# RetNet retention layer and gated MLP over prefill and decode rows

A Trainium2 kernel in Tile, and a series of changes to it. Each change is traced through the code, then its result is given.

The kernel runs a retention layer and then a gated MLP over 1024 sequence tokens and 8 decode rows. Matmul operands are split into high and low F32R parts, and `mm3` adds three products of them in PSUM. Weights arrive by DMA from `sp`, are split by `act`, `dve` and `pool`, and most MLP input products use a seven-product scheme over 2 by 2 blocks. Large working tiles share the slots of tag "s" and PSUM tiles share the 8 banks of tag "ps"; tracked accesses to each tile order the engines, while `later` and `run_later` push chosen work to a later step. Two `OutProj` passes each add a residual and apply a layer norm.

## The inputs

The reference program's inputs, by name, type and shape:

~~~text
x_prompt: float32 [1, 1024, 1024]
x_sample: float32 [8, 1, 1024]
state_ret: float32 [1, 8, 4, 256, 512]
ln_gain: float32 [2, 1024]
ln_bias: float32 [2, 1024]
w_in_ret: float32 [1, 1024, 6144]
gn_gain_ret: float32 [1, 2048]
w_out_ret: float32 [1, 2048, 1024]
w_in_mlp: float32 [1, 1024, 6144]
ln_gain_mlp: float32 [1, 2048]
ln_bias_mlp: float32 [1, 2048]
w_spatial: float32 [1, 8, 128, 128]
b_spatial: float32 [1, 8, 128]
w_out_mlp: float32 [1, 2048, 1024]
~~~

## The kernel

This version passes the check below. Parts that the changes do not touch are left out, as marked.

~~~python
import math
from contextlib import ExitStack
import numpy as np
import concourse.bass as bass
import concourse.tile as tile
from concourse import mybir
from concourse._compat import with_exitstack
from concourse.masks import make_identity
F32 = mybir.dt.float32
F32R = mybir.dt.float32r
AF = mybir.ActivationFunctionType
ALU = mybir.AluOpType
PSUM = bass.MemoryType.PSUM
DRAM = bass.MemoryType.DRAM
D = 1024
SEQ = 1024
NB = 8
T = SEQ + NB
H = 4
DV = 512
KT = 8
TB = SEQ // 128
CH = 256
NCH = SEQ // CH
GR = 8
MW = 2048
PAST = 8192
ALPHA = 4.0 ** 0.25
EPS = 1e-5
CW = 344
HT = T // 2
NSLOT = 48
GAMMA = [1.0 - 2.0 ** (-5.0 - h) for h in range(H)]
@with_exitstack
def retnet_gmlp_step(ctx: ExitStack, tc: tile.TileContext, a, o):
    nc = tc.nc
    act, dve, pool, pe, sp = nc.scalar, nc.vector, nc.gpsimd, nc.tensor, nc.sync
    ctx.enter_context(tc.manual_schedule())
    const = ctx.enter_context(tc.tile_pool(name="const", bufs=1))
    big = ctx.enter_context(tc.tile_pool(name="big", bufs=NSLOT))
    small = ctx.enter_context(tc.tile_pool(name="small", bufs=2))
    psp = ctx.enter_context(tc.tile_pool(name="psp", bufs=8, space=PSUM))
    dram = ctx.enter_context(tc.tile_pool(name="dram", bufs=1, space=DRAM))
    def S(name, shape=(128, T), dt=F32):
        return big.tile(list(shape), dt, tag="s", name=name)
    def PS(name):
        return psp.tile([128, 512], F32, tag="ps", name=name)
    def f(ap):
        return ap.bitcast(F32)
    def mm(out, lhs, rhs, start, stop, skip=False):
        pe.matmul(out, lhs, rhs, start=start, stop=stop, skip_group_check=skip)
    def mm3(out, lh, ll, rh, rl, start, stop, skip=False):
        mm(out, lh, rh, start, False, skip)
        mm(out, lh, rl, False, False, skip)
        mm(out, ll, rh, False, stop, skip)
    ident = const.tile([128, 128], F32, name="ident")
    make_identity(nc, ident)
    warm = psp.tile([128, 512], F32, tag="ps", name="warm")
    for _ in range(8):
        pe.transpose(warm[:, :128], ident, ident)
    mhalf = const.tile([128, 8], F32, name="mhalf")
    pool.memset(mhalf, -0.5)
    gneg = const.tile([128, 2 * H], F32, name="gneg")
    epsg = const.tile([128, 2 * H], F32, name="epsg")
    gng = const.tile([128, 16], F32, name="gng")
    bsp = const.tile([128, GR], F32, name="bsp")
    w00 = const.tile([NB, GR], F32, name="w00")
    b00 = const.tile([NB, GR], F32, name="b00")
    xd = const.tile([128, KT, 16], F32R, name="xd")
    yd = const.tile([128, 16, 16], F32R, name="yd")
    gd = const.tile([128, 16, NB], F32, name="gd")
    ydT = const.tile([128, 16, NB], F32, name="ydT")
    qd_dec = const.tile([128, H, 2, NB], F32, name="qd_dec")
    kd_dec = const.tile([128, H, 2, NB], F32, name="kd_dec")
    onehot = const.tile([128, NB * NB], F32R, name="onehot")
    pool.memset(f(onehot), 0.0)
    pool.memset(f(onehot)[:, 0:NB * NB:NB + 1], 1.0)
    mdT = const.tile([128, 16, NB], F32, name="mdT")
    vst = const.tile([128, TB, GR, 6], F32, name="vst")
    vmv = const.tile([128, TB, 2], F32, name="vmv")
    vrs = const.tile([128, TB], F32, name="vrs")
    qk_s = [dram.tile([128, 4, SEQ], F32, name=f"qk_s{h}") for h in range(H)]
    v_s = [dram.tile([128, TB, DV], F32, name=f"v_s{h}") for h in range(H)]
    g_s = [dram.tile([128, 4, SEQ], F32, name=f"g_s{h}") for h in range(H)]
    vd_s = [dram.tile([NB, DV], F32, name=f"vd_s{h}") for h in range(H)]
    x1_s = dram.tile([TB, 128, D], F32, name="x1_s")
    x1d_s = dram.tile([NB, D], F32, name="x1d_s")
    gv_s = [dram.tile([128, TB, 256], F32, name=f"gv_s{g}") for g in range(GR)]
    y_s = [dram.tile([128, 4, SEQ], F32, name=f"y_s{q}") for q in range(4)]
    raw, W = {}, {}
    NP = a["w"].shape[0]
    def wload(p):
        if p >= NP:
            return
        for half in range(2):
            wload_half(p, half)
    def wload_half(p, half):
        t = S(f"wr{p}_{half}", (128, 1024))
        sp.dma_start(t, a["w"][p, half])
        raw.setdefault(p, []).append(t)
    def wsplit(p, part, eng=dve):
        if p >= NP:
            return
        half, lo = divmod(part, 2)
        src = raw[p][half]
        if lo == 0:
            t = S(f"wh{p}_{half}", (128, 1024), F32R)
            act.copy(t, src)
            W.setdefault(p, []).append([t])
        else:
            t = S(f"wl{p}_{half}", (128, 1024), F32R)
            eng.tensor_tensor(t, src, f(W[p][half][0]), ALU.subtract)
            W[p][half].append(t)
    HOLD_LOAD, HOLD_SPLIT = (24, 25, 31, 32, 33, 63), (24, 31, 32, 63)
    PAIRS = (2, 6, 10, 14)
    later = []
    def run_later():
        todo, later[:] = later[:], []
        for fn in todo:
            fn()
# ... lines 121 to 145 left out
    def wk(p, kt, n_kt_half, cols):
        half, k = divmod(kt, n_kt_half)
        hh, ll = W[p][half]
        return hh[:, k * cols:(k + 1) * cols], ll[:, k * cols:(k + 1) * cols]
    def fm_piece(p, xh, xl, evac, kt_outer=False, per_group=None):
        def one(ps, kt, blk, c):
            wh, wl = wk(p, kt, 4, 256)
            wh, wl = wh[:, blk * 128:blk * 128 + 128], wl[:, blk * 128:blk * 128 + 128]
            sl = slice(c * CW, (c + 1) * CW)
            mm3(ps[:, :CW], wh, wl, xh[kt][:, sl], xl[kt][:, sl], kt == 0, kt == KT - 1)
# ... lines 156 to 165 left out
        for c in range(3):
# ... lines 167 to 175 left out
            evac(c, pss[0], pss[1])
    def tm_piece(p, xh, xl, xdec, evac, evac_dec, hook=None):
        n = 512 if p in PAIRS else 256
        def wt(kt):
            return wk(p + kt // 4, kt % 4, 2, 512) if p in PAIRS else wk(p, kt, 4, 256)
# ... lines 181 to 196 left out
    def dec_fold(ps, n, name, then):
        t16 = small.tile([16, 512], F32, tag="t16", bufs=1, name=f"t16{name}")
        t8 = small.tile([NB, 512], F32, tag="t8", bufs=1, name=f"t8{name}")
        r8 = small.tile([NB, 512], F32, tag="r8", name=f"r8{name}")
        act.copy(t16[:, :n], ps[:16, :n])
        act.dma_start(t8[:, :n], t16[8:16, :n])
        def add():
            dve.tensor_tensor(r8[:, :n], t16[:8, :n], t8[:, :n], ALU.add)
            then(r8)
        later.append(add)
    def rstd_of(var, eps, np_, n, name):
        t = small.tile([128, 8], F32, tag="rs_t", name=f"rst{name}")
        r = small.tile([128, 8], F32, tag="rs_r", name=f"rsr{name}")
# ... lines 210 to 218 left out
    def cuts(n, k):
        return [slice(i * (n // k), (i + 1) * (n // k)) for i in range(k)]
# ... lines 221 to 223 left out
    def xload(kt, k=1):
        xr[kt] = S(f"xr{kt}")
        for cs in cuts(T, k):
            sp.dma_start(xr[kt][:, cs], a["xT"][kt][:, cs])
    def w0load(kt):
        cs = slice(kt * 256, (kt + 1) * 256)
        sp.dma_start(w0[:, cs], a["w"][0, 0][:, cs])
    def w0split(kt):
        cs = slice(kt * 256, (kt + 1) * 256)
        act.copy(w0h[:, cs], w0[:, cs])
        dve.tensor_tensor(w0l[:, cs], w0[:, cs], f(w0h[:, cs]), ALU.subtract)
# ... lines 235 to 269 left out
    def rotary(p, h, is_k):
        st = {}
        def evac(c, p1, p2):
            if c == 0:
                st["o"] = (S(f"ro{p}_0"), S(f"ro{p}_1"))
# ... lines 275 to 295 left out
    def v_evac(p, h):
# ... lines 297 to 304 left out
        def dec(ps):
            dec_fold(ps, DV, f"v{p}", lambda r: sp.dma_start(vd_s[h], r))
        return evac, dec
    def g_evac(p, h, part):
        st = {}
        def evac(c, p1, p2):
            if c == 0:
                st["t"] = (S(f"g{p}_0"), S(f"g{p}_1"))
# ... lines 313 to 321 left out
    NU = H * NB
# ... lines 323 to 375 left out
    def dec_norm(h):
        st = small.tile([128, 2, 6], F32, tag="st", bufs=4, name=f"dst{h}")
        mv = small.tile([128, 2, 2], F32, tag="mv", bufs=3, name=f"dmv{h}")
# ... lines 379 to 382 left out
        def norm():
            r = small.tile([NB, 512], F32, tag="r8", name=f"don{h}")
            dve.tensor_scalar(r, ps, mv[:NB, 0, 0:1], rs[:NB, 0:1], ALU.subtract, ALU.mult)
            later.append(lambda: later.append(lambda: dec_y(h, r)))
# ... lines 387 to 394 left out
    def dec_gate():
        dve.tensor_tensor(ydT, ydT, gd, ALU.mult)
        dve.tensor_copy(yd[:, :, 0:8], ydT)
        dve.tensor_tensor(yd[:, :, 8:16], ydT, f(yd[:, :, 0:8]), ALU.subtract)
    yT, RC = {}, {}
    NS = H * NCH
    R = [dict() for _ in range(NS + 3)]
# ... lines 402 to 484 left out
    def r_inner(n):
# ... lines 486 to 489 left out
        for ib in range(2):
            for jb in range(ib + 1):
                cs = slice((ib + jb) * 128, (ib + jb + 1) * 128)
                vs = slice(jb * DV, (jb + 1) * DV)
                mm3(r["o"][ib], phl[:, 0, cs], phl[:, 1, cs], vh[:, vs], vl[:, vs], jb == 0, c == 0 and jb == ib)
    def r_cross(n):
        r = R[n]
        if n % NCH == 0:
# ... lines 498 to 503 left out
    def r_stat(n):
        if n < 0:
            return
        h, c = divmod(n, NCH)
        r = R[n]
        st = small.tile([128, 2, 6], F32, tag="st", bufs=4, name=f"st{n}")
        mv = small.tile([128, 2, 2], F32, tag="mv", bufs=3, name=f"mv{n}")
        for ib in range(2):
            dve.bn_stats(st[:, ib, :], r["o"][ib])
        for ib in range(2):
            dve.bn_aggr(mv[:, ib, :], st[:, ib, :])
        r["mv"], r["rs"] = mv, rstd_of(mv[:, :, 1], epsg[:, 2 * h:2 * h + 2], 128, 2, f"n{n}")
    def r_on(n):
        if n < 0:
            return
        r = R[n]
        rs = r["rs"]
        nb = small.tile([128, 2], F32, tag="nb", name=f"nb{n}")
        dve.scalar_tensor_tensor(nb, r["mv"][:, :, 0], -1.0, rs[:, 0:2], ALU.mult, ALU.mult)
        on = S(f"on{n}", (128, 2, DV))
        for ib in range(2):
            act.activation(on[:, ib, :], r["o"][ib], AF.Identity, bias=nb[:, ib:ib + 1], scale=rs[:, ib:ib + 1])
        r["on"] = on
    def r_y(n):
        if n < 0:
            return
        h, c = divmod(n, NCH)
        r = R[n]
        on = r["on"]
        yT[h, c] = S(f"yT{h}_{c}", (128, 4, CH))
        for ep in range(2):
            ps = PS(f"y{n}_{ep}")
            for e in range(2):
                for ib in range(2):
                    pe.transpose(ps[:, e * CH + ib * 128:e * CH + (ib + 1) * 128],
                                 on[:, ib, (2 * ep + e) * 128:(2 * ep + e + 1) * 128], ident)
            for e in range(2):
                eb = 4 * h + 2 * ep + e
                dve.scalar_tensor_tensor(yT[eb // 4, c][:, eb % 4, :], ps[:, e * CH:(e + 1) * CH],
                                         gng[:, eb:eb + 1], r["g"][:, 2 * ep + e, :], ALU.mult, ALU.mult)
        r.clear()
    class OutProj:
        def __init__(self, p0, ysrc, yload, ydec, xres, xdres, layer):
            self.p0, self.ysrc, self.yload, self.ydec = p0, ysrc, yload, ydec
            self.xres, self.xdres, self.layer = xres, xdres, layer
            self.st = {}
            self.pre, self.yhl, self.dps, self.L = {}, {}, [], {}
        def ysplit(self, q, t2):
            if q > 3:
                return
            src = self.ysrc(q, t2)
            hh = S(f"yh{self.p0}_{q}_{t2}", (128, 4, 256), F32R)
            ll = S(f"yl{self.p0}_{q}_{t2}", (128, 4, 256), F32R)
            act.copy(hh, src)
            (pool if t2 % 2 else dve).tensor_tensor(ll, src, f(hh), ALU.subtract)
            self.yhl[q, t2] = (hh, ll)
        def pre_load(self, tb):
            if tb < TB:
                t = self.pre[tb] = S(f"pre{self.p0}_{tb}", (128, D))
                sp.dma_start(t, self.xres[tb * 128:(tb + 1) * 128, :])
            elif tb == TB:
                t = self.pre[tb] = S(f"pred{self.p0}", (NB, D))
                sp.dma_start(t, self.xdres)
        def group(self, q, n, tb):
            pp = self.p0 + 2 * q + n
            ps = PS(f"op{pp}_{tb}")
            hh, ll = self.yhl[q, tb // 2]
            sl = slice((tb % 2) * 128, (tb % 2) * 128 + 128)
            for k in range(4):
                wh, wl = wk(pp, k, 2, 512)
                mm3(ps, hh[:, k, sl], ll[:, k, sl], wh, wl, k == 0, k == 3)
            dst = self.pre[tb][:, n * 512:(n + 1) * 512]
            if q == 0:
                dve.scalar_tensor_tensor(dst, dst, ALPHA, ps, ALU.mult, ALU.add)
            else:
                dve.tensor_tensor(dst, dst, ps, ALU.add)
            if q == 3:
                self.ln_half(tb, n)
        def dec_group(self, q, n):
            pp = self.p0 + 2 * q + n
            for k in range(4):
                wh, wl = wk(pp, k, 2, 512)
                lhs = self.ydec[:, 4 * q + k, :]
                mm(self.dps[n][:16, :], lhs, wh, q == 0 and k == 0, False)
                mm(self.dps[n][:16, :], lhs, wl, False, q == 3 and k == 3)
        def dec_pre(self, n):
            dst = self.pre[TB][:, n * 512:(n + 1) * 512]
            dec_fold(self.dps[n], 512, f"pd{self.p0}_{n}",
                     lambda r: dve.scalar_tensor_tensor(dst, dst, ALPHA, r, ALU.mult, ALU.add))
        def ln_half(self, tb, i):
            np_ = NB if tb == TB else 128
            if i == 0:
                self.st[tb] = small.tile([128, 2, 6], F32, tag="st", bufs=4, name=f"lst{self.p0}_{tb}")
            dve.bn_stats(self.st[tb][:np_, i, :], self.pre[tb][:, i * 512:(i + 1) * 512])
        def ln_stats(self, tb):
            np_ = NB if tb == TB else 128
            st = self.st.pop(tb)
            mv = small.tile([128, 2, 2], F32, tag="mv", bufs=3, name=f"lmv{self.p0}_{tb}")[:, 0]
            dve.bn_aggr(mv[:np_], st[:np_])
            self.L[tb] = mv, rstd_of(mv[:np_, 1:2], EPS, np_, 1, f"l{self.p0}_{tb}")
        def ln_apply(self, tb, fin, cuts=1):
            np_ = NB if tb == TB else 128
            t, gain, bias = self.pre[tb], self.gain[:np_], self.bias[:np_]
            mv, rs = self.L[tb]
            n = D // cuts
            cut = [slice(i * n, (i + 1) * n) for i in range(cuts)]
            for cs in cut:
                dve.scalar_tensor_tensor(t[:, cs], t[:, cs], mv[:np_, 0:1], gain[:, cs], ALU.subtract, ALU.mult)
            for cs in cut:
                act.activation(t[:, cs], t[:, cs], AF.Copy, scale=rs[:np_, 0:1])
            def add(eng):
                for cs in cut:
                    eng.tensor_tensor(t[:, cs], t[:, cs], bias[:, cs], ALU.add)
                    fin(tb, t, cs)
            return add
        def run(self, fin, extra, last, early=None):
            p0 = self.p0
            self.dps = [PS(f"pd{p0}_{n}") for n in range(2)]
            for q in range(3):
                for n in range(2):
                    for tb in range(TB):
                        stream_step(p0 + 2 * q + n, tb)
                        if q == 0 and n == 0:
                            self.pre_load(tb + 2)
                        if n == 1 and q < 3:
                            if tb == 0:
                                self.yload(q + 1, 0)
# ... lines 631 to 643 left out
            self.group(3, 0, 0)
            wsplit(p0 + 7, 0)
            wsplit(p0 + 7, 1)
            self.group(3, 0, 1)
            wsplit(p0 + 7, 2)
            wsplit(p0 + 7, 3)
            run_later()
            self.dec_group(3, 0)
            self.dec_pre(0)
            pend = []
            for tb in range(TB):
                if tb + 2 < TB:
                    self.group(3, 0, tb + 2)
                self.group(3, 1, tb)
                self.ln_stats(tb)
                while pend:
                    pend.pop(0)(pool)
                extra(tb)
                if not last:
                    self.ln_apply(tb, fin)(pool)
                elif tb < TB - 2:
                    pend.append(self.ln_apply(tb, fin))
                elif tb == TB - 1:
                    add = self.ln_apply(tb - 1, fin)
                    self.ln_apply(tb, fin, 2)(dve)
                    add(pool)
                run_later()
                if tb == 0:
                    self.dec_group(3, 1)
                    self.dec_pre(1)
                if tb == 2:
                    for i in range(2):
                        self.ln_half(TB, i)
                    self.ln_stats(TB)
                if tb == 3:
                    self.ln_apply(TB, fin)(pool)
    x1 = {"pend": []}
    x1d = const.tile([128, KT, 16], F32R, name="x1d")
    def fin_b(tb, t, cs):
        sp.dma_start(x1_s[tb] if tb < TB else x1d_s, t)
        x1["pend"].append((tb, t))
    X, XR = {}, {}
    def x_cells(d, key, name, dt):
        d[key] = [S(f"{name}_{kp}", (128, 2, HT), dt) for kp in range(2)]
        return d[key]
    def x_op(key, kt, sl):
        hh, ll = X[key]
        return hh[kt // 2][:, kt % 2, sl], ll[kt // 2][:, kt % 2, sl]
    def x1_half(i):
        for j in range(2):
            x_cells(XR, (i, j), f"x1r{i}{j}", F32)
            X[f"a{i}{j}"] = [[S(f"x1{n}{i}{j}_{kp}", (128, 2, HT), F32R) for kp in range(2)] for n in "hl"]
    def x1_transpose():
        tb, t = x1["pend"].pop(0)
        if tb in (0, 4):
            x1_half(tb // 4)
        if tb == TB:
            ps = PS("xtd")
            for k in range(KT):
                pe.transpose(ps[:, k * NB:(k + 1) * NB], t[:, k * 128:(k + 1) * 128], ident[:NB, :NB])
            pk = ps[:, :KT * NB].rearrange("p (k t) -> p k t", k=KT)
            xdr = x1["d"] = small.tile([128, KT, NB], F32, tag="xdr", bufs=1, name="xdr")
            act.copy(xdr, pk)
            act.copy(x1d[:, :, 0:8], pk)
            dve.tensor_tensor(x1d[:, :, 8:16], pk, f(x1d[:, :, 0:8]), ALU.subtract)
            return
        i, col = tb // 4, (tb % 4) * 128
        sl = slice(col, col + 128)
        for j in range(2):
            ps = PS(f"xt{tb}_{j}")
            for k in range(4):
                pe.transpose(ps[:, k * 128:(k + 1) * 128], t[:, (j * 4 + k) * 128:(j * 4 + k + 1) * 128], ident)
            hh, ll = X[f"a{i}{j}"]
            for kp in range(2):
                p2 = ps[:, kp * 256:kp * 256 + 256].rearrange("p (k t) -> p k t", k=2)
                act.copy(hh[kp][:, :, sl], p2)
                dve.tensor_tensor(ll[kp][:, :, sl], p2, f(hh[kp][:, :, sl]), ALU.subtract)
                if i == 0:
                    act.copy(XR[i, j][kp][:, :, sl], p2)
    def x1_dec(i):
        sl, ds = slice(HT - 4, HT), slice(4 * i, 4 * i + 4)
        for j in range(2):
            for kp in range(2):
                k2 = slice(4 * j + 2 * kp, 4 * j + 2 * kp + 2)
                hh, ll = X[f"a{i}{j}"]
                pool.tensor_copy(hh[kp][:, :, sl], f(x1d[:, k2, ds]))
                pool.tensor_copy(ll[kp][:, :, sl], f(x1d[:, k2, 8 + 4 * i:12 + 4 * i]))
                if i == 0:
                    pool.tensor_copy(XR[i, j][kp][:, :, sl], x1["d"][:, k2, ds])
    def x1_raw(j, kp):
        hh, ll = X[f"a1{j}"]
        dve.tensor_tensor(XR[1, j][kp], f(hh[kp]), f(ll[kp]), ALU.add)
    def x1_sum(key, part):
        kp, sub = divmod(part, 2)
        dst, in0, in1, op = {"s1": ((1, 0), (1, 0), (1, 1), ALU.add), "s2": ((1, 0), (1, 0), (0, 0), ALU.subtract),
                             "s3": ((0, 0), (1, 1), (1, 0), ALU.subtract),
                             "s4": ((0, 1), (0, 1), (1, 0), ALU.subtract)}[key]
        if part == 0:
            X[key] = [[S(f"x{key}{n}_{k}", (128, 2, HT), F32R) for k in range(2)] for n in "hl"]
        r = XR[dst][kp]
        if sub == 0:
            dve.tensor_tensor(r, XR[in0][kp], XR[in1][kp], op)
            act.copy(X[key][0][kp], r)
        else:
            dve.tensor_tensor(X[key][1][kp], r, f(X[key][0][kp]), ALU.subtract)
    def extra_b(tb):
        if tb >= 3:
            x1_transpose()
        if tb == 7:
# ... lines 753 to 757 left out
        if 2 <= tb <= 5:
            wsplit(32, tb - 2, eng=pool)
    def ysrc_b(q, t2):
        return yT.pop((q, t2))
    outb = OutProj(24, ysrc_b, lambda q, t2: None, yd, a["x"], a["xs"], 0)
    def dhook(p):
# ... lines 764 to 800 left out
    mask = RC["mask"] = S("mask", (128, 384))
    pool.memset(mask, 1.0)
    for ms in (mask[:, :CH], mask[:, CH:]):
        pool.affine_select(out=ms, in_=ms, pattern=[[1, ms.shape[-1]]], compare_op=ALU.is_ge, fill=0.0, base=0,
                           channel_multiplier=-1)
    r_pre(0)
    r_load(2)
    for n in range(NS):
        run_later()
        if n == 4:
            dec_gate()
        r_stat(n - 1)
        r_pre(n + 1)
        r_state(n)
        r_inner(n)
        if n % NCH == 1:
            r_cross(n)
        r_y(n - 1)
        if n % NCH != 1:
            r_cross(n)
        r_load(n + 3)
        if n == NS - 5:
            wload(24)
        if n == NS - 4:
            wload(25)
        if n >= NS - 4:
            wsplit(24, n - NS + 4, eng=pool)
        if n == NS - 1:
            for t2 in range(4):
                outb.ysplit(0, t2)
            outb.pre_load(0)
            outb.pre_load(1)
    r_stat(NS - 1)
    r_on(NS - 1)
    def r_last(q, n, tb):
        if q == 0 and n == 0 and tb == 3:
            r_y(NS - 1)
    outb.run(fin_b, extra_b, False, r_last)
    vd = [S(f"vd{i}", (NB, 1024)) for i in range(2)]
    def gv_dec(g, w):
        def dec(ps):
            dec_fold(ps, w, f"gv{g}", lambda r: act.activation(
                vd[g // 4][:, (g % 4) * 256:(g % 4) * 256 + w], r[:, :w], AF.Gelu))
        return dec
# ... lines 845 to 870 left out
    PRODUCTS = ("p5", "p1", "p3", "p6", "p2", "p7", "p4")
    XKEY = {"p5": "s1", "p1": "a00", "p3": "s4", "p6": "s2", "p2": "a01", "p7": "s3", "p4": "a11"}
    OUT = {"p5": (1, 1), "p1": (0, 0), "p3": (0, 1), "p6": (0, 1), "p2": (0, 0), "p7": (1, 1), "p4": (1, 0)}
    BANK = {"p5": "c", "p3": "c", "p2": "b", "p1": "a", "p6": "a", "p7": "a", "p4": "a"}
# ... lines 875 to 882 left out
    class Unit:
        FIRST = ("p5", "p1", "p2")
        def __init__(self, p, n):
            self.p, self.n, self.ps, self.op, self.q = p, n, {}, {}, {}
        def low(self, k, src):
            h, l = self.op[k]
            dve.tensor_tensor(l, src, f(h), ALU.subtract)
    class TmUnit(Unit):
        STEPS, PARTS = 4, ((0,), (1,), (2,), ())
        def load(self):
            self.b, self.seen = {}, set()
            for j, n in ((0, 1), (0, 0), (1, 1), (1, 0)):
                t = self.b[j, n] = S(f"wr{self.p}_{j}{n}", (128, 1024))
                sp.dma_start(t, a["w"][self.p + n, j])
        def prep(self, k, part):
            b = self.b
            if part == 0:
                if k == "p5":
                    b["t1"] = S(f"wt{self.p}_1", (128, 1024))
                    dve.tensor_tensor(b["t1"], b[0, 1], b[0, 0], ALU.subtract)
                if k == "p3":
                    b["t3"] = S(f"wt{self.p}_3", (128, 1024))
                    dve.tensor_tensor(b["t3"], b[1, 1], b[0, 1], ALU.subtract)
                if k == "p6":
                    dve.tensor_tensor(b[0, 1], b[1, 1], b["t1"], ALU.subtract)
                if k == "p4":
                    dve.tensor_tensor(b[1, 0], b[1, 0], b[0, 1], ALU.subtract)
            src = b[{"p5": "t1", "p1": (0, 0), "p3": (1, 1), "p6": (0, 1), "p2": (1, 0), "p7": "t3", "p4": (1, 0)}[k]]
            if part == 1:
                self.op[k] = [S(f"w{n}{self.p}_{k}", (128, 1024), F32R) for n in "hl"]
                act.copy(self.op[k][0], src)
            if part == 2:
                self.low(k, src)
# ... lines 916 to 931 left out
        def cell(self, i, n):
            if (i, n) not in self.q:
                self.q[i, n] = S(f"gv{self.n}_{i}{n}", (128, 4, 256))
            return self.q[i, n]
# ... lines 936 to 948 left out
        def out(self, i, n, gelu):
            t = self.cell(i, n)
            if gelu:
                act.activation(t, t, AF.Gelu)
            def stats():
                for b in range(4):
                    dve.bn_stats(vst[:, 4 * i + b, self.n + n, :], t[:, b, :])
                sp.dma_start(gv_s[self.n + n][:, 4 * i:4 * i + 4, :], t)
            later.append(stats)
        def dec(self, k):
# ... lines 959 to 962 left out
            for m, (j, n) in enumerate(where):
                out = self.dps[:16, n * 256:n * 256 + 256]
                start = head and m == 0
                for kt in range(4):
                    ws = slice(kt * 256, kt * 256 + 256)
                    for hl, w in enumerate(self.op[k]):
                        mm(out, x1d[:, 4 * j + kt, :], w[:, ws], start and kt == 0 and hl == 0,
                           kt == 3 and hl == 1, skip=not start)
            if where:
                self.seen.add(k)
                if len(self.seen) == 4:
                    gv_dec(self.n, 512)(self.dps)
    class FmUnit(Unit):
        STEPS, PARTS = 2, ((0, 1), (2, 3))
        BY_DMA = ("p5", "p6", "p7", "p4")
        def load(self):
            self.b = {}
            for j in range(2):
                t = S(f"wr{self.p}_{j}", (128, 2, 512))
                sp.dma_start(t, a["w"][self.p, j])
                for n in range(2):
                    self.b[j, n] = t[:, n, :]
        def prep(self, k, part):
            b = self.b
            if part == 0:
                if k == "p5":
                    t = S(f"wt{self.p}_1", (128, 2, 512))
                    b["t1"], b["t3"] = t[:, 0, :], t[:, 1, :]
                    dve.tensor_tensor(b["t1"], b[0, 1], b[0, 0], ALU.subtract)
                    dve.tensor_tensor(b["t3"], b[1, 1], b[0, 1], ALU.subtract)
                if k == "p6":
                    dve.tensor_tensor(b[0, 1], b[1, 1], b["t1"], ALU.subtract)
                if k == "p4":
                    dve.tensor_tensor(b[1, 0], b[1, 0], b[0, 1], ALU.subtract)
            src = b[{"p5": "t1", "p1": (0, 0), "p3": (1, 1), "p6": (0, 1), "p2": (1, 0), "p7": "t3", "p4": (1, 0)}[k]]
            if part == 1:
                t = S(f"w{self.p}_{k}", (128, 2, 512), F32R)
                self.op[k] = t[:, 0, :], t[:, 1, :]
                act.copy(t[:, 0, :], src)
            if part == 2:
                if k in self.BY_DMA:
                    act.mul(self.op[k][1], src, -1.0)
                else:
                    self.low(k, src)
            if part == 3 and k in self.BY_DMA:
                pool.dma_start(self.op[k][1], src, accum_op=ALU.add)
        def step(self, k, c):
# ... lines 1010 to 1015 left out
            for kt in range(4):
                ws = slice(kt * 128, kt * 128 + 128)
                mm3(ps, wh[:, ws], wl[:, ws], *x_op(XKEY[k], kt, sl), first and kt == 0, kt == 3, skip=not first)
            i, n = OUT[k]
            if k == "p5":
                if c == 0:
                    self.q = [S(f"{s}{self.n}") for s in "us"]
            t = self.q[n][:, i * HT + c * 258:i * HT + c * 258 + 258]
            if k in ("p5", "p1", "p3"):
                act.copy(t, ps)
            elif k == "p4":
                act.activation(t, ps, AF.Gelu)
            else:
                dve.tensor_tensor(t, t, ps, ALU.add)
            if c == 1:
                u, s = self.q
                if k == "p7" and self.n % 2:
                    later.append(lambda: act.activation(s, s, AF.Silu))
                if k == "p4":
                    def out():
                        act.activation(u[:, :HT], u[:, :HT], AF.Gelu)
                        if self.n % 2 == 0:
                            act.activation(s, s, AF.Silu)
                        later.append(lambda: dve.tensor_tensor(u, u, s, ALU.mult))
                    later.append(out)
    X1_SUMS = {10: (("s1", 0),), 12: (("s1", 2),), 13: (("s1", 1),), 14: (("s1", 3),), 16: (("s2", 0),),
               17: (("s2", 2),), 18: (("s4", 0),), 19: (("s4", 2),), 20: (("s4", 1),), 21: (("s4", 3),),
               23: (("s2", 1),), 24: (("s2", 3),), 25: (("s3", 0),), 26: (("s3", 2),), 27: (("s3", 1),),
               28: (("s3", 3),)}
    def hook_x1(s):
        if s in (1, 2, 4):
            x1_transpose()
        if s == 5:
            x1_dec(0)
            x1_dec(1)
        if 8 <= s < 12:
            x1_raw(s % 2, (s - 8) // 2)
        for key, part in X1_SUMS.get(s, ()):
            x1_sum(key, part)
        if 3 <= s <= 6:
            wsplit(33, s - 3)
    tms = [TmUnit(34 + 2 * m, 2 + 2 * m) for m in range(3)]
    fms = [FmUnit(40 + fb, fb) for fb in range(2 * GR)]
    LEAD, LOAD = 8, 16
    seq = products(tms + fms)
    first, at, n = {}, {}, 16
    for u, k in seq:
        first[u, k] = n
        n += u.STEPS
    for (u, k), n in first.items():
        if k == "p5":
            at.setdefault(n - LOAD if u is not tms[0] else 0, []).append(u.load)
        for m, parts in enumerate(u.PARTS):
            for part in parts:
                at.setdefault(n - LEAD + m, []).append(lambda u=u, k=k, part=part: u.prep(k, part))
    def before(s):
        run_later()
        for fn in at.pop(s, ()):
            fn()
    def hook(s):
        before(s)
        hook_x1(s)
    for g in range(2):
        tm_plain(32 + g, g, lambda i, g=g: hook(8 * g + i))
    def v_stats():
        for tb in range(TB):
            dve.bn_aggr(vmv[:, tb, :], vst[:, tb, :, :])
        rs = rstd_of(vmv[:, :, 1], EPS, 128, 8, "v")
        later.append(lambda: later.append(lambda: dve.tensor_copy(vrs, rs)))
    VD = {}
    def vd_stats():
        dst = small.tile([128, 4, 6], F32, tag="dst4", bufs=1, name="vdst")
        dmv = small.tile([128, 2, 2], F32, tag="dmv4", bufs=1, name="vdmv")
# ... lines 1089 to 1093 left out
        VD["r"] = small.tile([128, 8], F32, tag="drs4", bufs=1, name="vdrs")
        dve.tensor_copy(VD["r"][:NB, 0:1], drs[:NB, 0:1])
    def vd_load(i):
        gb = S(f"vdg{i}", (NB, 1024))
        bb = S(f"vdb{i}", (NB, 1024))
        sl = slice(i * 1024, (i + 1) * 1024)
        sp.dma_start(gb, a["mlng"][0, sl].partition_broadcast(NB))
        sp.dma_start(bb, a["mlnb"][0, sl].partition_broadcast(NB))
        VD[i] = (gb, bb)
    def vd_norm(i):
        gb, bb = VD[i]
        sl = slice(i * 1024, (i + 1) * 1024)
        t = vd[i]
        dve.scalar_tensor_tensor(t, t, VD["m"][:NB, 0, 0:1], gb, ALU.subtract, ALU.mult)
        dve.scalar_tensor_tensor(t, t, VD["r"][:NB, 0:1], bb, ALU.mult, ALU.add)
        sp.dma_start(o["mv"][:, sl], t)
        m = VD["d", i] = S(f"md{i}", (NB, 1024))
        for g in range(4):
            cs = slice(g * 256, (g + 1) * 256)
            gg = 4 * i + g
            dve.tensor_scalar(m[:, cs], t[:, cs], w00[:, gg:gg + 1], b00[:, gg:gg + 1], ALU.mult, ALU.add)
    def vd_tr(i):
        m = VD["d", i]
        ps = PS(f"md{i}")
        for k in range(8):
            pe.transpose(ps[:, k * NB:(k + 1) * NB], m[:, k * 128:(k + 1) * 128], ident[:NB, :NB])
        act.copy(mdT[:, 8 * i:8 * i + 8, :], ps[:, :8 * NB].rearrange("p (k t) -> p k t", k=8))
    y1d = const.tile([128, 16, 16], F32R, name="y1d")
    G = [dict() for _ in range(GR + 2)]
    def s_load(g):
        if g >= GR:
            return
        G[g]["v"] = []
        for half in range(2):
            t = S(f"lv{g}_{half}", (128, 4, 256))
            sp.dma_start(t, gv_s[g][:, half * 4:half * 4 + 4, :])
            G[g]["v"].append(t)
        gbw = S(f"gbw{g}", (128, 640))
        gt, bt, wr = gbw[:, 0:256], gbw[:, 256:512], gbw[:, 512:640]
        sp.dma_start(gt, a["mlng"][0, g * 256:(g + 1) * 256].partition_broadcast(128))
        sp.dma_start(bt, a["mlnb"][0, g * 256:(g + 1) * 256].partition_broadcast(128))
        sp.dma_start(wr, a["wsT"][g])
        G[g].update(gt=gt, bt=bt, wr=wr)
    def s_prep(g, part):
        if g >= GR:
            return
        q = G[g]
        if part == 0:
            wr = q["wr"]
            pool.affine_select(out=wr, in_=wr, pattern=[[1, 128]], compare_op=ALU.is_ge, fill=0.0, base=0,
                               channel_multiplier=-1)
            wh = small.tile([128, 128], F32R, tag="wsh", name=f"wsh{g}")
            wl = small.tile([128, 128], F32R, tag="wsl", name=f"wsl{g}")
            act.copy(wh, wr)
            dve.tensor_tensor(wl, wr, f(wh), ALU.subtract)
            q["w"] = (wh, wl)
            q["vhl"] = []
        half, k = divmod(part, 4)
        t = q["v"][half]
        tb = half * 4 + k
        dve.scalar_tensor_tensor(t[:, k, :], t[:, k, :], vmv[:, tb, 0:1], q["gt"], ALU.subtract, ALU.mult)
        dve.scalar_tensor_tensor(t[:, k, :], t[:, k, :], vrs[:, tb:tb + 1], q["bt"], ALU.mult, ALU.add)
        if k == 3:
            hh = S(f"vh{g}_{half}", (128, 4, 256), F32R)
            ll = S(f"vl{g}_{half}", (128, 4, 256), F32R)
            act.copy(hh, t)
            act.mul(ll, t, -1.0)
            pool.dma_start(ll, t, accum_op=ALU.add)
            q["vhl"].append((hh, ll))
    def s_mix(g):
        q = G[g]
        wh, wl = q["w"]
        q["m"] = []
        for half in range(2):
            hh, ll = q["vhl"][half]
            t = S(f"mx{g}_{half}", (128, 4, 256))
            for c in range(2):
                ps = PS(f"mx{g}_{half}_{c}")
                mm3(ps, wh, wl, hh[:, 2 * c:2 * c + 2, :], ll[:, 2 * c:2 * c + 2, :], True, True)
                act.activation(t[:, 2 * c:2 * c + 2, :], ps.rearrange("p (a b) -> p a b", a=2), AF.Identity,
                               bias=bsp[:, g:g + 1])
            q["m"].append(t)
    def s_y(g, blk):
        q = G[g]
        fb = 2 * g + blk
        ug = fms[fb].q[0]
        for half in range(2):
            ps = PS(f"yt{g}_{blk}_{half}")
            for k in range(4):
                pe.transpose(ps[:, k * 128:(k + 1) * 128], q["m"][half][:, k, blk * 128:(blk + 1) * 128], ident)
            if half == 0:
                y = q["yt"] = S(f"yy{g}_{blk}", (128, 1024))
            dve.tensor_tensor(y[:, half * 512:(half + 1) * 512], ps, ug[:, half * HT:half * HT + 512], ALU.mult)
        sp.dma_start(y_s[fb // 4][:, fb % 4, :], y)
        t = small.tile([128, NB], F32, tag="ydt", name=f"ydt{fb}")
        ugd = ug.rearrange("p (i t) -> p i t", i=2)[:, :, 512:HT]
        dve.tensor_tensor(t.rearrange("p (i t) -> p i t", i=2), mdT[:, fb, :].rearrange("p (i t) -> p i t", i=2), ugd,
                          ALU.mult)
        dve.tensor_copy(y1d[:, fb, 0:8], t)
        dve.tensor_tensor(y1d[:, fb, 8:16], t, f(y1d[:, fb, 0:8]), ALU.subtract)
    YC = {}
    def yload_c(q, t2):
        if q > 3:
            return
        t = YC[q, t2] = S(f"ly{q}_{t2}", (128, 4, 256))
        sp.dma_start(t, y_s[q][:, :, t2 * 256:(t2 + 1) * 256])
    outc = OutProj(56, lambda q, t2: YC.pop((q, t2)), yload_c, y1d, x1_s.rearrange("t p d -> (t p) d"), x1d_s, 1)
    PREP0 = [(0, o) for o in range(11, 16)] + [(1, o) for o in range(3)]
    def hook_c2(fb, o):
        g, odd = divmod(fb, 2)
        if fb == 0:
            if o == 0:
                s_load(0)
            if o == 2:
                vd_load(0)
            if o == 4:
                vd_stats()
                vd_load(1)
            if o == 8:
                v_stats()
            if o in (7, 9):
                vd_norm((o - 7) // 2)
            if o == 12:
                vd_tr(0)
            if o == 14:
                vd_tr(1)
        if g == 0:
            if (fb, o) in PREP0:
                s_prep(0, PREP0.index((fb, o)))
            if (fb, o) == (1, 5):
                s_load(1)
            if (fb, o) == (1, 9):
                s_mix(0)
            if (fb, o) == (1, 12):
                s_y(0, 0)
            if odd and o in (10, 11, 12, 13):
                s_prep(1, o - 10)
        elif odd:
            if o == 0:
                s_load(g + 1)
            if o == 2:
                s_mix(g)
            if o in (4, 6, 8, 10):
                s_prep(g + 1, (o - 4) // 2)
        if g and not odd and o in (0, 2, 4, 6):
            s_prep(g, 4 + o // 2)
        if o == 7 and fb > 1:
            s_y((fb - 1) // 2, (fb - 1) % 2)
        if fb == 2 * GR - 1:
            if o == 4:
                wload(56)
            if o in (6, 7, 8, 9):
                wsplit(56, o - 6)
                yload_c(0, o - 6)
            if o == 10:
                wload(57)
            if 10 <= o < 14:
                outc.ysplit(0, o - 10)
            if o == 13:
                outc.pre_load(0)
                outc.pre_load(1)
    period = {}
    for fb in range(2 * GR):
        end = first[fms[fb + 1], "p5"] if fb + 1 < 2 * GR else first[fms[fb], "p5"] + 18
        for s in range(first[fms[fb], "p5"], end):
            period[s] = fb, s - first[fms[fb], "p5"]
    for u, k in seq:
        for i in range(u.STEPS):
# ... lines 1262 to 1268 left out
    def last_y(q, n, tb):
        if q == 0 and n == 0 and tb in (2, 4):
            s_y(GR - 1, tb // 2 - 1)
    def fin_c(tb, t, cs):
        sp.dma_start(o["ys"] if tb == TB else o["yp"][tb * 128:(tb + 1) * 128, cs], t[:, cs] if tb < TB else t)
# ... lines 1274 to 1279 left out
    def w_in(w):
        n = w.shape[1] // 256
        return w.reshape(2, 4, 128, n, 256).transpose(3, 0, 2, 1, 4).reshape(n, 2, 128, 1024)
    def w_out(w):
        return w.reshape(4, 2, 2, 128, 2, 512).transpose(0, 4, 1, 3, 2, 5).reshape(8, 2, 128, 1024)
    def w_pair(w):
        n = w.shape[1] // 512
        return w.reshape(2, 2, 2, 128, n, 512).transpose(4, 0, 1, 3, 2, 5).reshape(2 * n, 2, 128, 1024)
    def w_both(u, g):
        w = np.stack([u.reshape(2, 4, 128, 16, 128), g.reshape(2, 4, 128, 16, 128)])
        return w.transpose(4, 1, 3, 0, 2, 5).reshape(16, 2, 128, 1024)
# ... lines 1291 to 1327 left out
_OUT = {"yp": (SEQ, D), "ys": (NB, D), "rp": (H, 256, DV), "rs": (NB, H, 256, DV), "mv": (NB, MW)}
def kernel(**inputs):
# ... lines 1330 to 1333 left out
    a = {k: nc.dram_tensor("in_" + k, v.shape, F32, kind="ExternalInput").ap() for k, v in arrays.items()}
    o = {k: nc.dram_tensor("out_" + k, s, F32, kind="ExternalOutput").ap() for k, s in _OUT.items()}
# ... lines 1336 to 1341 left out
~~~

## The check

Each version is built for the chip and then run in the instruction-level simulator with its race detector on. The run must end, and the outputs must be finite and agree with the reference within bounds. A version can fail by a data race (a PSUM bank conflict among them), a semaphore race, a deadlock, NaN or inf, wrong values, a read of memory that it has not written, or a refusal by the build. The simulator fills memory that was never written with NaN and refuses most reads of bytes that still belong to an earlier tile. Tile gives a tile its slot at its first write; tiles of one tag take their slots in the order in which the code first writes them, while other ready work may be reordered; a deadlock over slots is found when the kernel is built.

## Change 1, to the kernel above

This one passes the check and is taken as given; a later change starts from it.

~~~diff
--- before.py
+++ after.py
@@ -29,7 +29,7 @@
 EPS = 1e-5
 CW = 344
 HT = T // 2
-NSLOT = 48
+NSLOT = 49
 GAMMA = [1.0 - 2.0 ** (-5.0 - h) for h in range(H)]
 @with_exitstack
 def retnet_gmlp_step(ctx: ExitStack, tc: tile.TileContext, a, o):
@@ -548,7 +548,7 @@
             self.xres, self.xdres, self.layer = xres, xdres, layer
             self.st = {}
             self.pre, self.yhl, self.dps, self.L = {}, {}, [], {}
-        def ysplit(self, q, t2):
+        def ysplit(self, q, t2, eng=None):
             if q > 3:
                 return
             src = self.ysrc(q, t2)
@@ -734,7 +734,7 @@
         hh, ll = X[f"a1{j}"]
         dve.tensor_tensor(XR[1, j][kp], f(hh[kp]), f(ll[kp]), ALU.add)
     def x1_sum(key, part):
-        kp, sub = divmod(part, 2)
+        kp, sub = divmod(part, 3)
         dst, in0, in1, op = {"s1": ((1, 0), (1, 0), (1, 1), ALU.add), "s2": ((1, 0), (1, 0), (0, 0), ALU.subtract),
                              "s3": ((0, 0), (1, 1), (1, 0), ALU.subtract),
                              "s4": ((0, 1), (0, 1), (1, 0), ALU.subtract)}[key]
@@ -743,6 +743,7 @@
         r = XR[dst][kp]
         if sub == 0:
             dve.tensor_tensor(r, XR[in0][kp], XR[in1][kp], op)
+        elif sub == 1:
             act.copy(X[key][0][kp], r)
         else:
             dve.tensor_tensor(X[key][1][kp], r, f(X[key][0][kp]), ALU.subtract)
@@ -974,7 +975,7 @@
                     gv_dec(self.n, 512)(self.dps)
     class FmUnit(Unit):
         STEPS, PARTS = 2, ((0, 1), (2, 3))
-        BY_DMA = ("p5", "p6", "p7", "p4")
+        BY_DMA = ("p3", "p2", "p7")
         def load(self):
             self.b = {}
             for j in range(2):
@@ -1038,10 +1039,13 @@
                             act.activation(s, s, AF.Silu)
                         later.append(lambda: dve.tensor_tensor(u, u, s, ALU.mult))
                     later.append(out)
-    X1_SUMS = {10: (("s1", 0),), 12: (("s1", 2),), 13: (("s1", 1),), 14: (("s1", 3),), 16: (("s2", 0),),
-               17: (("s2", 2),), 18: (("s4", 0),), 19: (("s4", 2),), 20: (("s4", 1),), 21: (("s4", 3),),
-               23: (("s2", 1),), 24: (("s2", 3),), 25: (("s3", 0),), 26: (("s3", 2),), 27: (("s3", 1),),
-               28: (("s3", 3),)}
+    X1_SUMS = {}
+    for n, (key, part) in {10: ("s1", 0), 11: ("s1", 3), 13: ("s1", 2), 14: ("s1", 5), 15: ("s2", 0), 16: ("s2", 3),
+                           18: ("s4", 0), 19: ("s4", 3), 20: ("s4", 2), 21: ("s4", 5), 23: ("s2", 2), 24: ("s2", 5),
+                           25: ("s3", 0), 26: ("s3", 3), 28: ("s3", 2), 29: ("s3", 5)}.items():
+        X1_SUMS.setdefault(n, []).append((key, part))
+        if part % 3 == 0:
+            X1_SUMS.setdefault(n + 1, []).append((key, part + 1))
     def hook_x1(s):
         if s in (1, 2, 4):
             x1_transpose()
@@ -1065,9 +1069,10 @@
     for (u, k), n in first.items():
         if k == "p5":
             at.setdefault(n - LOAD if u is not tms[0] else 0, []).append(u.load)
+        lead = LEAD + (4 if isinstance(u, FmUnit) and k in u.BY_DMA else 0)
         for m, parts in enumerate(u.PARTS):
             for part in parts:
-                at.setdefault(n - LEAD + m, []).append(lambda u=u, k=k, part=part: u.prep(k, part))
+                at.setdefault(n - lead + m, []).append(lambda u=u, k=k, part=part: u.prep(k, part))
     def before(s):
         run_later()
         for fn in at.pop(s, ()):
@@ -1198,7 +1203,8 @@
         t = YC[q, t2] = S(f"ly{q}_{t2}", (128, 4, 256))
         sp.dma_start(t, y_s[q][:, :, t2 * 256:(t2 + 1) * 256])
     outc = OutProj(56, lambda q, t2: YC.pop((q, t2)), yload_c, y1d, x1_s.rearrange("t p d -> (t p) d"), x1d_s, 1)
-    PREP0 = [(0, o) for o in range(11, 16)] + [(1, o) for o in range(3)]
+    PREP0 = [(0, 11), (0, 13), (0, 15), (1, 1), (1, 3), (1, 5), (1, 7), (1, 9)]
+    PREP1 = [(1, 11), (1, 13), (2, 1), (2, 3), (2, 5), (2, 7), (2, 9), (2, 11)]
     def hook_c2(fb, o):
         g, odd = divmod(fb, 2)
         if fb == 0:
@@ -1211,23 +1217,17 @@
                 vd_load(1)
             if o == 8:
                 v_stats()
-            if o in (7, 9):
-                vd_norm((o - 7) // 2)
-            if o == 12:
-                vd_tr(0)
-            if o == 14:
-                vd_tr(1)
+        if (fb, o) in ((1, 2), (4, 2)):
+            vd_norm(fb // 4)
+        if (fb, o) in ((1, 10), (4, 10)):
+            vd_tr(fb // 4)
+        if (fb, o) in PREP0:
+            s_prep(0, PREP0.index((fb, o)))
+        if (fb, o) in PREP1:
+            s_prep(1, PREP1.index((fb, o)))
         if g == 0:
-            if (fb, o) in PREP0:
-                s_prep(0, PREP0.index((fb, o)))
             if (fb, o) == (1, 5):
                 s_load(1)
-            if (fb, o) == (1, 9):
-                s_mix(0)
-            if (fb, o) == (1, 12):
-                s_y(0, 0)
-            if odd and o in (10, 11, 12, 13):
-                s_prep(1, o - 10)
         elif odd:
             if o == 0:
                 s_load(g + 1)
@@ -1235,20 +1235,24 @@
                 s_mix(g)
             if o in (4, 6, 8, 10):
                 s_prep(g + 1, (o - 4) // 2)
-        if g and not odd and o in (0, 2, 4, 6):
+        elif g > 1 and o in (0, 2, 4, 6):
             s_prep(g, 4 + o // 2)
+        if (fb, o) == (2, 0):
+            s_mix(0)
+        if (fb, o) == (2, 4):
+            s_y(0, 0)
         if o == 7 and fb > 1:
             s_y((fb - 1) // 2, (fb - 1) % 2)
         if fb == 2 * GR - 1:
             if o == 4:
                 wload(56)
             if o in (6, 7, 8, 9):
-                wsplit(56, o - 6)
+                wsplit(56, o - 6, eng=pool)
                 yload_c(0, o - 6)
             if o == 10:
                 wload(57)
             if 10 <= o < 14:
-                outc.ysplit(0, o - 10)
+                outc.ysplit(0, o - 10, pool)
             if o == 13:
                 outc.pre_load(0)
                 outc.pre_load(1)
~~~

## Change 2, on top of change 1

~~~diff
--- before.py
+++ after.py
@@ -555,7 +555,7 @@
             hh = S(f"yh{self.p0}_{q}_{t2}", (128, 4, 256), F32R)
             ll = S(f"yl{self.p0}_{q}_{t2}", (128, 4, 256), F32R)
             act.copy(hh, src)
-            (pool if t2 % 2 else dve).tensor_tensor(ll, src, f(hh), ALU.subtract)
+            (eng or (pool if t2 % 2 else dve)).tensor_tensor(ll, src, f(hh), ALU.subtract)
             self.yhl[q, t2] = (hh, ll)
         def pre_load(self, tb):
             if tb < TB:
@@ -709,17 +709,20 @@
             return
         i, col = tb // 4, (tb % 4) * 128
         sl = slice(col, col + 128)
+        todo = []
         for j in range(2):
             ps = PS(f"xt{tb}_{j}")
             for k in range(4):
                 pe.transpose(ps[:, k * 128:(k + 1) * 128], t[:, (j * 4 + k) * 128:(j * 4 + k + 1) * 128], ident)
-            hh, ll = X[f"a{i}{j}"]
             for kp in range(2):
-                p2 = ps[:, kp * 256:kp * 256 + 256].rearrange("p (k t) -> p k t", k=2)
-                act.copy(hh[kp][:, :, sl], p2)
-                dve.tensor_tensor(ll[kp][:, :, sl], p2, f(hh[kp][:, :, sl]), ALU.subtract)
-                if i == 0:
-                    act.copy(XR[i, j][kp][:, :, sl], p2)
+                hh, ll = (X[f"a{i}{j}"][n][kp][:, :, sl] for n in range(2))
+                todo.append((ps[:, kp * 256:kp * 256 + 256].rearrange("p (k t) -> p k t", k=2), hh, ll, (j, kp)))
+                act.copy(hh, todo[-1][0])
+        for p2, hh, ll, _ in todo:
+            dve.tensor_tensor(ll, p2, f(hh), ALU.subtract)
+        if i == 0:
+            for p2, _, _, (j, kp) in todo:
+                act.copy(XR[i, j][kp][:, :, sl], p2)
     def x1_dec(i):
         sl, ds = slice(HT - 4, HT), slice(4 * i, 4 * i + 4)
         for j in range(2):
~~~

It makes ysplit use its eng argument and regroups x1_transpose so that all copies to hh come first, then the subtractions, then the XR copies. Two things are to be checked: whether each todo entry pairs its half of ps with the hh, ll and XR cells of the same (j, kp), and whether the new order of first writes can obtain its slots of tag "s".

`ysplit` calls without `eng` keep the choice by `t2 % 2`; the four calls in `hook_c2` now use `pool` on `src` and `f(hh)`, both SBUF tiles. In `x1_transpose` the generator is unpacked inside the `kp` loop, so `X[f"a{i}{j}"][n][kp]` is looked up with the current j and kp, next to columns `kp * 256` onward of that j's `ps`. The entry carries `(j, kp)`, and the last loop takes both from it. Every subtraction and XR copy therefore meets its own half. The call itself keeps two of the 8 "ps" tiles live meanwhile.

The call at tb 0 first-writes four hh, four ll and four XR tiles, 12 in all; the one at tb 4 first-writes 8, since `x1_raw` starts `XR[1, j]`. These tiles are all read after the call, so none is returned inside it in either order. The 49 slots already had to hold the same set at its end, and first writes outside the call keep their places. Each ll needs only an earlier hh and `ps`, each XR only `ps`, and `pe` reads `t` without needing any of the 12, so the regrouping closes no circle.

Verdict: it passes the check.

Result: the version passed the check.

## Change 3, on top of change 2

~~~diff
--- before.py
+++ after.py
@@ -612,6 +612,10 @@
             for cs in cut:
                 act.activation(t[:, cs], t[:, cs], AF.Copy, scale=rs[:np_, 0:1])
             def add(eng):
+                if eng is None:
+                    pool.dma_start(t, bias, accum_op=ALU.add)
+                    later.append(lambda: fin(tb, t, cut[0]))
+                    return
                 for cs in cut:
                     eng.tensor_tensor(t[:, cs], t[:, cs], bias[:, cs], ALU.add)
                     fin(tb, t, cs)
@@ -676,7 +680,7 @@
                         self.ln_half(TB, i)
                     self.ln_stats(TB)
                 if tb == 3:
-                    self.ln_apply(TB, fin)(pool)
+                    self.ln_apply(TB, fin)(None if last else pool)
     x1 = {"pend": []}
     x1d = const.tile([128, KT, 16], F32R, name="x1d")
     def fin_b(tb, t, cs):
~~~

It gives add a path that adds the bias by an accumulating DMA and defers fin through later, used only for the NB decode rows of the last layer norm. Two things are to be checked: whether t and bias cover the same NB rows in pool.dma_start, and whether the deferred fin_c runs before the kernel ends and reads pre[TB] after the accumulate has landed.

`pre_load` makes `self.pre[TB]` with `S(f"pred{self.p0}", (NB, D))`, a tile of 8 rows and 1024 columns. In `ln_apply(TB, fin)` the count `np_` is `NB`, so `bias` is `self.bias[:np_]`, also 8 rows. With `cuts` at 1 the replaced addition ran over the single slice of columns 0 to 1024. The DMA names the same rows of `t` and `bias`. The first `OutProj` has `last` false and still passes `pool`.

The call at `tb == 3` stands after that iteration's `run_later()`, so the lambda enters `later` with iterations 4 to 7 still to come. The `run_later()` that iteration 4 reaches empties the list and calls it once. `fin_c` with tb equal to `TB` stores the whole of `t` to `o["ys"]`. The scaling by `act` precedes the accumulate in code and writes the same tile, and the store reads that tile, so both edges are tracked. The Trainium skill's page "DMA: Bandwidth & Descriptors" says that accumulation is issued from GpSimd and that the full completion count means the data has landed; the store waits for that count and reads finished rows.

Verdict: it passes the check.

Result: the version passed the check.

## Change 4, on top of change 2

~~~diff
--- before.py
+++ after.py
@@ -612,6 +612,10 @@
             for cs in cut:
                 act.activation(t[:, cs], t[:, cs], AF.Copy, scale=rs[:np_, 0:1])
             def add(eng):
+                if eng is None:
+                    pool.dma_start(t, bias, accum_op=ALU.add)
+                    later.append(lambda: fin(tb, t, cut[0]))
+                    return
                 for cs in cut:
                     eng.tensor_tensor(t[:, cs], t[:, cs], bias[:, cs], ALU.add)
                     fin(tb, t, cs)
@@ -656,17 +660,18 @@
                     self.group(3, 0, tb + 2)
                 self.group(3, 1, tb)
                 self.ln_stats(tb)
-                while pend:
-                    pend.pop(0)(pool)
+                while pend and tb < TB - 1:
+                    pend.pop(0)(None)
                 extra(tb)
                 if not last:
                     self.ln_apply(tb, fin)(pool)
-                elif tb < TB - 2:
+                elif tb < TB - 1:
                     pend.append(self.ln_apply(tb, fin))
-                elif tb == TB - 1:
-                    add = self.ln_apply(tb - 1, fin)
-                    self.ln_apply(tb, fin, 2)(dve)
-                    add(pool)
+                else:
+                    run_later()
+                    add = self.ln_apply(tb, fin, 2)
+                    pend.pop()(dve)
+                    add(dve)
                 run_later()
                 if tb == 0:
                     self.dec_group(3, 1)
@@ -676,7 +681,7 @@
                         self.ln_half(TB, i)
                     self.ln_stats(TB)
                 if tb == 3:
-                    self.ln_apply(TB, fin)(pool)
+                    self.ln_apply(TB, fin)(None if last else pool)
     x1 = {"pend": []}
     x1d = const.tile([128, KT, 16], F32R, name="x1d")
     def fin_b(tb, t, cs):
~~~

It adds the last layer norm's bias by accumulating DMA for the decode rows and most row blocks, deferring fin through later, and leaves the final two blocks to dve. Two things are to be checked: whether pend holds exactly block TB - 2 when pend.pop() is reached, and whether every deferred fin_c runs once and reads t after its accumulate has landed.

`pend` starts as an empty list. For tb from 0 to 6 the branch `elif tb < TB - 1` appends one entry, and for tb from 1 to 6 the `while` first removes the entry of the iteration before. Iteration 6 thus removes block 5 and appends block 6. In iteration 7 the condition `tb < TB - 1` is false, so nothing is removed and `pend.pop()` returns block 6, which is `TB - 2`. Blocks 6 and 7 are added by `dve` and call `fin` directly.

Blocks 0 to 5 take the `None` path in iterations 1 to 6, and the later `run_later()` of each iteration calls their lambda. The decode rows take it after iteration 3's `run_later()` and are called in iteration 4. The list is emptied as it is read, so each lambda runs once, with `tb`, `t` and `cut` of its own `ln_apply` call. The accumulate writes `t` and `fin_c` reads it. By the Trainium skill's page "DMA: Bandwidth & Descriptors" a full completion count means landed data, and the tracked dependency makes `sp` wait for it. All eight blocks and the decode rows are stored complete.

Verdict: it passes the check.

Result: the version passed the check.
